# A change to a kernel

A Trainium2 kernel in raw Bass. Each change is traced through the code before it is run; then its result is given, and at the end why.

## The inputs

From the reference program:

~~~python
D_MODEL = 2048
BATCH = 1
SEQ = 256
DEPTH = 1
D_MIX = D_MODEL
D_RWKV = D_MIX // 2
RWKV_HEAD = 64
RWKV_HEADS = D_RWKV // RWKV_HEAD
D_POOL = D_MIX - D_RWKV
POOL_WINDOWS = (2, 4, 8, 16)
N_POOL_GROUPS = len(POOL_WINDOWS)
POOL_GROUP = D_POOL // N_POOL_GROUPS
DECAY_LORA = max(32, int(round(1.8 * D_RWKV ** 0.5 / 32)) * 32)
AAA_LORA = max(32, int(round(1.8 * D_RWKV ** 0.5 / 32)) * 32)
GATE_LORA = max(32, int(round(0.6 * D_RWKV ** 0.8 / 32)) * 32)
RWKV_SPLITS = (D_RWKV, 2 * D_RWKV, 3 * D_RWKV, 3 * D_RWKV + DECAY_LORA, 3 * D_RWKV + DECAY_LORA + AAA_LORA)
N_RWKV_COLS = 3 * D_RWKV + DECAY_LORA + AAA_LORA + GATE_LORA
D_IN = N_RWKV_COLS + D_POOL
D_FF = ((8 * D_MODEL // 3 + 255) // 256) * 256
CONV_WIDTH = 3
N_MOD = 6
RMS_EPS = 1e-6
GN_EPS = 64e-5
L2_EPS = 1e-12
D_CONV = D_MODEL // 2
N_HEADS = 16
N_KV_HEADS = 4
HEAD_DIM = 64
D_ATTN = N_HEADS * HEAD_DIM
D_KV = N_KV_HEADS * HEAD_DIM
WINDOW = 128
BLOCK = 128
ROPE_THETA = 10000.0
EPS = 1e-6
def setup_inputs(seed=0):
    out = dict(first_inputs(seed))
    for name, value in second_inputs(seed + 1).items():
        if name != "x":
            out[name + "_2"] = value
    return out
def setup_inputs(seed=0):
    import zlib
    import numpy as np
    out = dict(_drawn_inputs(seed))
    spreads = {}
    factors = {'a0': 3.887,
     'ln_x_w': 3.633,
     'ln_x_b': 8.0,
     'pool_b': 8.0,
     'conv_b': 7.147,
     'norm_mix_g_2': 2.962,
     'b_gate_2': 8.0,
     'sink_logits_2': 64.0,
     'norm_ffn_g_2': 14.03,
     'ffn_conv_b_2': 13.757,
     'norm_final_g_2': 7.875}
    for name, (base, spread) in spreads.items():
        noise = np.random.default_rng([zlib.crc32(name.encode()), seed]).standard_normal(out[name].shape)
        drawn = base * np.exp(spread * noise) if base else spread * noise
        out[name] = jnp.asarray(drawn.astype(out[name].dtype))
    for name, factor in factors.items():
        out[name] = (out[name] * factor).astype(out[name].dtype)
    return out
~~~

## The kernel

This version passes the check below. Parts that the changes do not touch are left out, as marked.

~~~python
from contextlib import ExitStack
import concourse.bass as bass
from concourse import mybir
ALU = mybir.AluOpType
ACT = mybir.ActivationFunctionType
AX = mybir.AxisListType
F32 = mybir.dt.float32
F32R = mybir.dt.float32r
P = 128
T = 256
DM = 2048
KT = DM // P
HEAD = 64
# ... lines 14 to 20 left out
CH = 64
# ... lines 22 to 24 left out
DKT = 15
# ... lines 26 to 92 left out
C_RES = {"ident": 0, "ones": 128, "headones": 256, "eps": 384, "rms_eps": 384, "gn_eps": 385}
# ... lines 94 to 103 left out
def quarters(s, n, part):
    if s == SEGMENTS - 1:
        return [2 * n + part] if n < SEG_HALVES else []
    first = n + n // 2
    return [first] if part == 0 else [first + 1] if n % 2 else []
# ... lines 109 to 132 left out
def blocks_program(nc, stream, x_in, param_in, lora_in, pool_w_in, pool_inv_in, res_in, wkv_in, att_in, out):
    with ExitStack() as ctx:
# ... lines 135 to 161 left out
        def layout(at=0):
# ... lines 163 to 189 left out
        zmat = rec("zmat", [P, 8, CH])
# ... lines 191 to 195 left out
        state = rec("state", [P, 2, 2, HEAD])
        faded = wssq[:, 0:2 * HEAD].rearrange("p (a n) -> p a n", a=2)
# ... lines 198 to 200 left out
        t2 = rec("t2", [P, 2, T])
# ... lines 202 to 228 left out
        row_norm, twice_norm, key_cols, group_cols = small[:, 26:28], small[:, 28:30], small[:, 0:8], small[:, 8:16]
        head_pair = res[:, 256:384].rearrange("p (h d) -> p h d", h=2)[:, :, 0]
        ident = res[:, 0:128]
# ... lines 232 to 240 left out
        bank = [ctx.enter_context(nc.psum_tensor(f"bank{n}", [P, 512], F32)) for n in range(4)]
        banks4 = ctx.enter_context(nc.psum_tensor("banks4", [P, 4, 512], F32))
        bank += [banks4[:, n] for n in range(4)]
        aux, ada = bank[2], bank[3]
        rstd, rstd_twice = aux[:, T:2 * T], ada[:, T:2 * T]
# ... lines 246 to 262 left out
        kk_cols, kk_wide, kk_scaled = sem("kk_cols"), sem("kk_wide"), sem("kk_scaled")
        gn_cols, gn_wide = sem("gn_cols"), sem("gn_wide")
# ... lines 265 to 272 left out
        inverse_ready = sem("inverse_ready")
        from_state, from_state_out, r_mm, r_ready, u_mm, u_ready = sem("from_state"), sem("from_state_out"), sem("r_mm"), sem("r_ready"), sem("u_mm"), sem("u_ready")
        s_mm, s_ready, y_mm, y_ready = sem("s_mm"), sem("s_ready"), sem("y_mm"), sem("y_ready")
        var_in, var_sum, gn_std, gn_out, mixed = (
            sem("var_in"), sem("var_sum"), sem("gn_std"), sem("gn_out"), sem("mixed"))
        pool_z, pool_mm, pool_out = sem("pool_z"), sem("pool_mm"), sem("pool_out")
        rot_mm, roped, vt_mm, vt_ready = sem("rot_mm"), sem("roped"), sem("vt_mm"), sem("vt_ready")
        score_mm, masked, shifted, expd, divided = sem("score_mm"), sem("masked"), sem("shifted"), sem("expd"), sem("divided")
        av_mm, av_ready = sem("av_mm"), sem("av_ready")
        kk_half, kk_raw, normed_y, convolved = sem("kk_half"), sem("kk_raw"), sem("normed_y"), sem("convolved")
        yahi_ready, ya_ready, merged, small_out = sem("yahi_ready"), sem("ya_ready"), sem("merged"), sem("small_out")
        pt_mm, pt_ready, o_mm, oahi_ready, oa_ready = sem("pt_mm"), sem("pt_ready"), sem("o_mm"), sem("oahi_ready"), sem("oa_ready")
        def tile_bank(t):
            if isinstance(t, tuple):
                return bank[((0, 1, 3, 7) if t[0] == "wout" else (4, 5, 6, 7))[t[1]]][:, :]
            for phase in ("up1", "up2"):
                n = t - FIRST_TILE[phase]
                if 0 <= n < TILES[phase]:
                    return bank[(0, 1, 4, 5)[n % 4]][:, :]
            n = t - FIRST_TILE["wout"]
            if 0 <= n < TILES["wout"]:
                return bank[(0, 1, 3, 7)[n % 4]][:, :]
            n = t - FIRST_TILE["ao"]
            if 0 <= n < TILES["ao"] and n % 4 < 2:
                return bank[(3, 7)[n % 4]][:, :]
            return bank[t % 2][:, :]
        def large_half(t):
            return tile_bank(t)[:, 0:T]
        def small_half(t):
            return tile_bank(t)[:, T:2 * T]
        def pcol(name, n, count=1):
            return par[:, bass.ds(PCOL[name] + n, count)] if not isinstance(n, int) else par[:, PCOL[name] + n:PCOL[name] + n + count]
        def one(t, n):
            if isinstance(n, int):
                return t[:, n]
            return t[:, bass.ds(n, 1)].rearrange("p o n -> p (o n)")
        def col(t, n):
            return t[:, n:n + 1] if isinstance(n, int) else t[:, bass.ds(n, 1)]
        def flat(t):
            return t.rearrange("p a b -> p (a b)")
        def half(e):
# ... lines 314 to 319 stand in the diff
            return t[:, n:n + 2] if isinstance(n, int) else t[:, bass.ds(n, 2)]
        FILLS = ["h1", "mixed", "h2", "u1", "gmix", "u2"]
        SUMS = ["x0", "x1", "x2", "x4", "x5"]
        READ_BEFORE = {"h1": 0, "mixed": 2 * (FIRST_CHUNK["wout"]), "h2": 2 * FIRST_CHUNK["up1"]}
        def make_chain(eng, counter):
            now = {"n": 0, "i": 0, "per": 0, "due": 0}
            def link(ins):
                now["n"] += 1
                ins.then_inc(counter, 1)
                eng.wait_ge(counter, now["n"] + now["per"] * now["i"])
            def enter(i, start, per):
                now["due"] = now["n"] + per
                now["n"] -= per * start
                now["i"], now["per"] = i, per
            def leave(start, times):
                per = now["per"]
                now["n"] += per * start
                assert now["n"] == now["due"], f"{now['n'] - now['due']} links more in the loop's body than said"
                now["n"] += per * (times - 1)
                now["i"], now["per"] = 0, 0
            return link, enter, leave
        block = ctx.enter_context(nc.Block())
        @block.sync
        def _(sp):
            sp.dma_start(par[:], param_in).then_inc(par_loaded, 16)
            sp.dma_start(res[:], res_in).then_inc(res_loaded, 16)
            def load(r):
                static, i, per = r
                dst = raw[:, static % RING].rearrange("p k n -> p (k n)")
                if isinstance(i, int):
                    src = stream[source(static + per * i)]
                else:
                    src = stream[bass.ds(per * i + source(static), 1)].rearrange("o p n -> p (o n)")
                sp.dma_start(dst, src).then_inc(raw_full[static % RING], 16)
            def load_four(phase):
                for n in range(4):
                    r = PLACE[FIRST_CHUNK[phase]] + n
                    freed(r - RING)
                    first, kt = RAW[0] if phase == "lora" else source(r - n), FOUR_ORDER[phase][4 * n]
                    src = stream[first:first + 4, :, kt * P:(kt + 4) * P].rearrange("j p n -> p j n")
                    dst = raw[:, r % RING].rearrange("p (j k) n -> p j (k n)", j=4)
# ... lines 361 to 399 left out
        def _(pe):
# ... lines 401 to 404 left out
            def blocks_product(k, t, blocks, pair, starts, stops, ready=None):
                for n, (b, kt) in enumerate(blocks):
# ... lines 407 to 410 left out
                    nc.tensor.matmul(tile_bank(t), wh, flat(pair[:, kt]), start=starts and n == 0, stop=False)
# ... lines 412 to 441 left out
            def ada_chunk(r, n):
# ... lines 443 to 447 left out
                for g in range(4):
                    mm = nc.tensor.matmul(ada[32 * g:32 * g + 32, :], crep[:, kt], src[:, 512 * g:512 * g + 512],
                                          start=kt == 0, stop=kt == KT - 1, tile_position=(0, 32 * g))
                mm.then_inc(ada_used, 1)
            def ada_turn(n):
                pe.wait_ge(ada_copied, n + 1)
                for b in range(4):
                    mm = nc.tensor.transpose(aux[:, b * P:(b + 1) * P], ada_row[:, b * P:(b + 1) * P], ident)
                mm.then_inc(ada_turned, 1)
            def stat(name):
# ... lines 458 to 470 left out
                token_sums(aux, ((ssq, one_col), (ft[:, 1], one_col))).then_inc(stat_ready, 1)
            def spread(dst, cols, signal):
                for b in range(2):
                    mm = nc.tensor.transpose(dst[:, b * P:(b + 1) * P], cols[:, b:b + 1].to_broadcast([P, P]), ident)
# ... lines 475 to 495 left out
            def lora_decay(j):
                if j >= 2:
                    pe.wait_ge(lora_out, 4 * (j - 2) + 4)
                for p in range(2):
                    for c in range(2):
                        d = (2 * j + p) * P + 64 * c
                        for w in range(2):
                            mm = nc.tensor.matmul(work[2 * (j % 2) + w][half(c), p * T:(p + 1) * T], lora_w[half(w), 0, d:d + 64],
                                                  lora_x[half(w), 0], start=True, stop=True, tile_position=(64 * w, 64 * c))
# ... lines 505 to 514 left out
            def hold(signal, value):
                pe.wait_ge(signal, value)
                pe.sem_inc(pe_held, 1)
            def products_step(g):
                hold(prep_done, g + 1)
                for j in range(4):
                    p, hh = j // 2, j % 2
                    for w in range(2):
                        for q in range(2):
                            rows, m = half(q), 4 * q + j
                            for e in range(2):
                                c = 2 * hh + e
                                dst = work[m // 2][half(e), (m % 2) * 256 + w * 128:(m % 2) * 256 + w * 128 + 128]
                                mm = nc.tensor.matmul(dst, bk[rows, p, w, c * CH:(c + 1) * CH],
                                                      ar[rows, p, c].rearrange("p a t -> p (a t)"), start=True, stop=True,
                                                      tile_position=(64 * q, 64 * e))
                            if hh == 1 and w == 1:
                                mm.then_inc(products, 1)
            def turn_step(g):
                pe.wait_ge(products_masked, 4 * g + 4)
                hold(token_shifted, LORA_CHUNKS + 6 + 6 * g)
                for n in range(12):
                    ph, w = n // 3, n % 3
                    p, hh = ph // 2, ph % 2
                    cols = slice(hh * P, hh * P + P)
                    dst = work[n // 4][:, (n % 4) * P:(n % 4 + 1) * P]
                    if w == 2:
                        mm = nc.tensor.matmul(dst, vraw[:, p, cols], centring[:], start=True, stop=True)
                    else:
                        mm = nc.tensor.transpose(dst, bk[:, p, w, cols], ident)
                    if n % 4 == 3:
                        mm.then_inc(turned, 1)
            def pairs(level, order):
                for ks in order:
                    for j in range(2):
                        for k in ks:
                            for e in range(2):
                                yield 2 * k + j, k, e, half_of(k, level, e)
# ... lines 553 to 555 left out
            def z_step(g, level):
                hold(level_ready, 6 * g + level + 1)
                if level == 0:
                    for m in range(8):
                        for e in range(2):
                            mm = nc.tensor.matmul(work[3][half(e), m * CH:(m + 1) * CH], bm[half(e), 0, m], eye[half(e), :],
                                                  start=True, stop=True, tile_position=(64 * e, 64 * e))
                else:
                    hold(level_done, 5 * g + level)
                    if level == 1:
                        hold(tok_ready, 3 * g + 3)
                    for m, k, e, t in pairs(level, PAIRS[level % 2]):
                        dst, cols = level_tile(k, level, m % 2)
                        mm = nc.tensor.matmul(dst[half(t), cols], bm[half(e), level % 2, m], tinvt[half(e), m], start=True,
                                              stop=True, tile_position=(64 * e, 64 * t))
                mm.then_inc(level_z, 1)
            def t_step(g, level):
                hold(level_zs, 5 * g + level)
                if level > 1:
                    hold(inverse_ready, 10 * g + 2 * level - 2)
                if level < 5:
                    for m, k, e, t in pairs(level, PAIRS[level % 2]):
                        dst, cols = level_tile(k, level, m % 2)
                        mm = nc.tensor.matmul(dst[half(e), cols], tinv[half(t), m], zmat[half(t), m], start=True,
                                              stop=True, tile_position=(64 * t, 64 * e))
                    mm.then_inc(level_t, 1)
                for m, k, e, t in pairs(level, ((0, 1), (3, 2))):
                    new = half_of(k, level + 1, e)
                    at = 128 * (k // 2) + CH * (m % 2)
                    mm = nc.tensor.matmul(work[2 if t == new else 3][half(new), at:at + CH], zmat[half(t), m], tinv[half(t), m],
                                          start=True, stop=True, tile_position=(64 * t, 64 * new))
                mm.then_inc(level_t, 1)
            def rows_of(c):
                hh, e = c // 2, c % 2
                return 64 * e, [(4 * q + 2 * p + hh, p, q, 2 * p + hh) for p in range(2) for q in range(2)]
            def av_step(g):
                hold(level_zs, 5 * g + 5)
                for hh in range(2):
                    for q in range(2):
                        for e in range(2):
                            for p in range(2):
                                at = (2 * hh + q) * CH
                                to = half_of(p, 0, e)
                                mm = nc.tensor.matmul(work[e][half(to), at:at + CH], nb[half(e), 4 * q + 2 * p + hh, 2],
                                                      tok[half(e), 2 * p + hh, 2, half(q)], start=True, stop=True,
                                                      tile_position=(64 * e, 64 * to))
                mm.then_inc(av_mm, 1)
            def r_step(g, c):
                hold(s_ready, 3 * g + c)
                for m, p, q, ph in rows_of(c)[1]:
                    to = half_of(p, 0, c % 2)
                    mm = nc.tensor.matmul(work[q][half(to), 256:256 + CH], ar[half(q), p, c, 0], state[half(q), c % 2, p],
                                          start=True, stop=True, tile_position=(64 * q, 64 * to))
                mm.then_inc(r_mm, 1)
                for p in range(2):
                    for q in range(2):
                        at = 2 * CH * c + p * CH
                        mm = nc.tensor.matmul(work[2][half(q), at:at + CH], state[half(q), c % 2, p], ar[half(q), p, c, 1],
                                              start=True, stop=True, tile_position=(64 * q, 64 * q))
                mm.then_inc(from_state, 1)
            def u_step(g, c):
                e = c % 2
                if c == 0:
                    hold(inverse_ready, 10 * g + 10)
                    hold(av_ready, g + 1)
                else:
                    hold(r_ready, 3 * g + c)
                for q in range(2):
                    for p in range(2):
                        at = half_of(p, 0, e)
                        src = av[half(at), 0, 0, q] if c == 0 else rs[half(at), e, q]
# ... lines 627 to 636 stand in the diff
                        cols = slice(64 * q, 64 * q + 64)
# ... lines 638 to 648 stand in the diff
                        for m, _, q, ph in heads[2 * p:2 * p + 2]:
                            rows = slice(64 * q, 64 * q + 64)
                            dst = work[3][rows, p * T + c * CH:p * T + (c + 1) * CH]
                            lhs = tok[e:e + 64, ph, 2, rows] if values is None else values[e:e + 64, 2 * p + q]
# ... lines 653 to 658 stand in the diff
            def head_columns(src):
# ... lines 660 to 671 stand in the diff
                if g == NGROUP - 1:
                    pe.wait_ge(mod_ready, 6)
                else:
                    pe.wait_ge(kk_scaled, g + 2)
# ... lines 676 to 685 stand in the diff
                head_columns(flat(t2[:])).then_inc(kk_sum, 1)
            def bonus_step(i):
                pe.wait_ge(bonus_in, i + 1)
                if i:
                    pe.wait_ge(gn_out, i)
                head_sum(t1).then_inc(bonus_sum, 1)
            def recurrence_step(n, g):
                first = {0: (products_step, ()), 1: (z_step, (0,)), 2: (t_step, (1,)), 3: (t_step, (2,)),
                         4: (t_step, (3,)), 5: (t_step, (4,)), 6: (t_step, (5,)), 7: (u_step, (0,)),
                         8: (r_step, (1,)), 10: (u_step, (2,)), 11: (r_step, (3,)), 13: (var_step, ())}
                then = {1: (z_step, (1,)), 2: (z_step, (2,)), 3: (z_step, (3,)), 4: (z_step, (4,)),
                        5: (z_step, (5,)), 6: (av_step, ()), 8: (u_step, (1,)), 9: (r_step, (2,)), 11: (u_step, (3,))}
                (first if g == NGROUP - 1 else then)[14] = (var_spread, ())
                states = {(7, 1): 0, (9, 0): 1, (10, 1): 2}
                for part, steps in ((0, first), (1, then)):
                    if (n, part) == (1, 0):
                        turn_step(g)
                    if n in steps:
                        step, more = steps[n]
# ... lines 705 to 712 stand in the diff
                h = wkv_half(s, q // 2)
                k = 2 * FIRST_CHUNK["wkv"] + h
                t = FIRST_TILE["wkv"] + h // 2
                if h % 2 == 0 and q % 2 == 0:
                    tile_wait(t, 0, 0)
                if q % 2 == 0:
                    pe.wait_ge(lo_ready, k + 1)
                blocks = [(b, 8 * (h % 2) + b) for b in range(4 * (q % 2), 4 * (q % 2) + 4)]
                mm = blocks_product(k, t, blocks, act2, q % 4 == 0, q % 4 == 3)
                if q % 2 == 1:
                    mm.then_inc(half_used, 1)
            def opening():
                ada_chunk(ADA_PLACE[0], ADA0)
                for n in range(OPEN_FIRST, 16):
                    full_half("wkv", n, 0, 0, free=n < OPEN_FIRST + 4)
                    for j in LORA_AT.get(n, ()):
                        if j == 0:
                            pe.wait_ge(lora_loaded, 16)
                            pe.wait_ge(lora_act, 1)
                            pe.wait_ge(tile_sum, 4)
                        lora_decay(j)
                    if n == 6:
                        pe.wait_ge(lora_act, 3)
                    if 6 <= n <= 9:
                        lora_gate(n - 6)
                    for a in (1, 2) if n == OPEN_FIRST else (n,):
                        ada_chunk(ADA_PLACE[a], ADA0 + a)
                    if n == 6:
                        kk_step(0)
                    if n == 8:
                        kk_spread(0)
                    if n == 14:
                        bonus_step(0)
            def pool_step(j):
                pe.wait_ge(pool_z, j + 1)
                if j == 0:
                    pe.wait_ge(pool_loaded, 32)
                if j == 3:
                    pe.wait_ge(pool_out, 2)
                for d in range(2):
                    for k in range(2):
                        mm = nc.tensor.matmul(work[j % 3][:, d * T:(d + 1) * T], pool_w[:, j, k, d], mix[:, NR + 2 * j + k],
                                              start=k == 0, stop=k == 1)
                mm.then_inc(pool_mm, 1)
            def segment(s):
                last = s == SEGMENTS - 1
                for n in range(16):
                    steps = recurrence_step(n, s - 1)
                    for part in range(2):
                        for q in quarters(s, n, part):
                            quarter(s, q)
                        if part == 1 and n % 2 == 0 and not last:
                            for a in (n, n + 1):
                                ada_chunk(ADA_PLACE[KT * s + a], ADA0 + KT * s + a)
                        next(steps)
                        if n == 10 and part == 0 and not last:
# ... lines 769 to 822 left out
            for s in range(2):
                for p in range(2):
                    mm = nc.tensor.transpose(work[1][:, s * 256 + p * P:s * 256 + (p + 1) * P],
                                             qkv[:, 10 + p, s * P:(s + 1) * P], ident)
            mm.then_inc(vt_mm, 1)
            branches(1)
            def attend(n, i, kv):
# ... lines 830 to 833 left out
                if n == 1:
# ... lines 835 to 839 left out
                    for b in range(2):
                        for c in range(2):
                            for e in range(2):
                                at = b * P + 64 * c
                                mm = nc.tensor.matmul(work[1 + e][half(c), b * T:(b + 1) * T], qr[half(e), at:at + 64],
                                                      qkv[half(e), 8 + kv], start=True, stop=True, tile_position=(64 * e, 64 * c))
                                if b == 1 and c == 1:
                                    mm.then_inc(score_mm, 1)
                if n == 4:
                    pe.wait_ge(divided, j + 1)
                    for e in range(2):
                        for b in range(2):
                            for s in range(2):
                                mm = nc.tensor.transpose(work[1 + e][:, s * T + b * P:s * T + (b + 1) * P],
                                                         prob[:, e, b, s * P:(s + 1) * P], ident)
# ... lines 855 to 893 left out
        def _(act):
# ... lines 895 to 907 left out
            def std(name):
                act.wait_ge(stat_ready, SUMS.index(name) + 1)
                nc.scalar.activation(row_norm, aux[:, 0:2], ACT.Sqrt, bias=rms_eps, scale=1.0 / DM).then_inc(std_ready, 1)
# ... lines 911 to 936 left out
            nc.scalar.activation(crep[:], par[:, 0:KT].unsqueeze(2).to_broadcast([P, KT, 32]), ACT.Silu).then_inc(crep_ready, 1)
# ... lines 938 to 1000 left out
            def keys_out(g):
                act.wait_ge(av_mm, g + 1)
                nc.scalar.activation(av[:].rearrange("p e h q t -> p e (h q t)"), banks4[:, 0:2, 0:256], ACT.Copy).then_inc(av_ready, 1)
            def state_part(g, c):
                act.wait_ge(from_state, 3 * g + c)
                act.wait_ge(mixed, g)
                nc.scalar.activation(t2[:, :, c * CH:(c + 1) * CH], work[2][:, 2 * CH * c:2 * CH * (c + 1)].rearrange("p (a t) -> p a t", a=2),
                                     ACT.Copy).then_inc(from_state_out, 1)
            def variance_in(g):
                act.wait_ge(y_ready, g + 1)
                nc.scalar.activation(flat(zmat[:]), flat(t2[:]), ACT.Square).then_inc(var_in, 1)
            def group_std(g):
                act.wait_ge(var_sum, g + 1)
                nc.scalar.activation(group_cols, aux[:, 0:8], ACT.Sqrt, bias=gn_eps, scale=1.0 / HEAD).then_inc(gn_std, 1)
            def group_affine(g):
                act.wait_ge(gn_out, 1 + g)
                for p in range(2):
                    nc.scalar.activation(t2[:, p], t2[:, p], ACT.Identity, scale=pcol("ln_w", p + 2 * g), bias=pcol("ln_b", p + 2 * g))\
                        .then_inc(normed_y, 1)
            def decay_out(i):
                act.wait_ge(cumulated, i + 1)
                nc.scalar.activation(flat(ep[:]), flat(en[:]), ACT.Exp, scale=-EXP_HALF).then_inc(decays, 1)
                nc.scalar.activation(flat(ea[:]), flat(ea[:]), ACT.Exp, scale=-EXP_HALF).then_inc(decays, 1)
                act.wait_ge(decays, 2 + 3 * i)
                nc.scalar.activation(flat(en[:]), flat(en[:]), ACT.Exp, scale=EXP_HALF).then_inc(decays, 1)
            def square_keys(i):
                act.wait_ge(kk_raw, i + 1)
                nc.scalar.activation(flat(t2[:]), flat(kk), ACT.Square).then_inc(kk_sq, 1)
            def key_norm(i):
                act.wait_ge(kk_sum, i + 1)
                nc.scalar.activation(key_cols, aux[:, 0:8], ACT.Sqrt).then_inc(kk_norm, 1)
# ... lines 1032 to 1046 left out
            def segment(s):
                g, last = s - 1, s == SEGMENTS - 1
                for n in range(0 if s else OPEN_FIRST, 17):
# ... lines 1050 to 1071 left out
                    if last and n == 1:
                        act.dma_start(pool_w[:].rearrange("p g a b n -> p (g a b n)"), pool_w_in).then_inc(pool_loaded, 16)
                        act.dma_start(flat(pool_inv[:]), pool_inv_in).then_inc(pool_loaded, 16)
# ... lines 1075 to 1212 left out
            nc.scalar.activation(flat(vtok[:]), work[1][:, :], ACT.Copy).then_inc(vt_ready, 1)
            branches(1)
            def attend(n, i, kv):
# ... lines 1216 to 1224 left out
                if n == 4:
                    for e in range(2):
# ... lines 1227 to 1230 left out
                        nc.scalar.activation(flat(pt[:, 2 * e:2 * e + 2]), work[1 + e][:, :], ACT.Copy).then_inc(pt_ready, 1)
# ... lines 1232 to 1271 left out
        def _(dve):
# ... lines 1273 to 1295 left out
            def reciprocal_std(name):
                dve.wait_ge(std_ready, SUMS.index(name) + 1)
                nc.vector.reciprocal(row_norm, row_norm).then_inc(rows_ready, 1)
# ... lines 1299 to 1341 left out
            nc.vector.scalar_tensor_tensor(out=centring[:], in0=headones, scalar=-1.0 / HEAD, in1=ident, op0=ALU.mult, op1=ALU.add)\
                .then_inc(derived, 1)
            dve.wait_ge(derived, 4)
            def mod_columns(n):
                dve.wait_ge(ada_turned, n + 1)
                src = aux[:, :].rearrange("p (b g r) -> p g b r", b=4, g=4)[:, :, :, 0]
# ... lines 1348 to 1354 left out
            mod_columns(0)
            mod_columns(1)
            norm_scale(0, 1, "norm1_g")
            reciprocal_std("x0")
            spread_done("x0")
            cut_lo(0)
            cut_lo(1)
            fill_lo("h1", lambda n: col(gs[:, 0], n), 0, phase="lora")
            def token_shift(dst, t, mu):
                nc.vector.scalar_tensor_tensor(out=dst[:, 1:T], in0=joined[:, t % 2, 0:T - 1], scalar=mu, in1=dst[:, 1:T],
                                               op0=ALU.mult, op1=ALU.add).then_inc(token_shifted, 1)
            def join_first(j):
                if j >= 2:
                    dve.wait_ge(token_shifted, j - 1)
                join(joined[:, j % 2], "lora", j, four=True)
            def lora_shifted(j):
                dve.wait_ge(scaled, j + 1)
                token_shift(lora_x[:, j], j, pcol("mu", j))
            join_first(0)
            join_first(1)
            lora_shifted(0)
            join_first(2)
            lora_shifted(1)
            join_first(3)
            lora_shifted(2)
            def preparation(n, i):
                late = 1 if i else 0
                if n == 1:
                    if i == 0:
                        dve.wait_ge(lora_out, 4)
                        dve.wait_ge(wkv_loaded, 16)
                        link(nc.vector.tensor_copy(eye_pair.rearrange("p (m t) -> p m t", m=2), eye.unsqueeze(1).to_broadcast([P, 2, CH])))
                    for p in range(2):
                        ins = nc.vector.tensor_tensor_scan(en[:, p], scanmask, one(mix, p + 2 * i), 0.0, ALU.mult, ALU.add)
                        link(ins)
                    nc.vector.tensor_tensor(ea[:], en[:], kept(mix, 2 * i), ALU.subtract).then_inc(cumulated, 1)
                if n == 4 + 2 * late:
                    dve.wait_ge(token_shifted, LORA_CHUNKS + 2 + 6 * i)
                    nc.vector.tensor_scalar(kk[:, 0], kraw[:, 0], pcol("k_k", 2 * i), None, ALU.mult).then_inc(kk_half, 1)
                    dve.wait_ge(kk_half, i + 1)
                    nc.vector.tensor_scalar(kk[:, 1], kraw[:, 1], pcol("k_k", 2 * i + 1), None, ALU.mult).then_inc(kk_raw, 1)
# ... lines 1396 to 1402 stand in the diff
                    for p in range(2):
                        link(nc.vector.tensor_scalar(t1[:, p], one(aa, p + 2 * i), pcol("k_a", p + 2 * i), col(om_ka, p + 2 * i),
                                                     ALU.mult, ALU.add))
                    link(nc.vector.tensor_tensor(t1, t1, kraw[:], ALU.mult))
                if n == 9 + late:
                    dve.wait_ge(kk_wide, i + 1)
                    nc.vector.tensor_tensor(kk, kk, aux[:, :].rearrange("p (a t) -> p a t", a=2), ALU.mult).then_inc(kk_scaled, 1)
                    dve.wait_ge(kk_scaled, i + 1)
                    dve.wait_ge(decays, 3 * i + 3)
                    link(nc.vector.tensor_tensor(bk[:, :, 1], t1, en[:], ALU.mult))
                    link(nc.vector.tensor_tensor(bk[:, :, 0], kk, kept(aa, 2 * i), ALU.mult))
                    link(nc.vector.tensor_tensor(bk[:, :, 0], bk[:, :, 0], en[:], ALU.mult))
                if n == 10 + late:
                    link(nc.vector.scalar_tensor_tensor(out=t1[:, 0], in0=rraw[:, 0], scalar=pcol("r_k", 2 * i), in1=t1[:, 0],
                                                        op0=ALU.mult, op1=ALU.mult))
                    nc.vector.scalar_tensor_tensor(out=t1[:, 1], in0=rraw[:, 1], scalar=pcol("r_k", 2 * i + 1), in1=t1[:, 1],
                                                   op0=ALU.mult, op1=ALU.mult).then_inc(bonus_in, 1)
                if n == 14:
                    chunks = "p a (c t) -> p (a c) t"
                    arv = ar[:].rearrange("p a c w t -> p (a c) w t")
                    link(nc.vector.tensor_tensor(arv[:, :, 1], rraw[:].rearrange(chunks, c=4), ep[:].rearrange(chunks, c=4), ALU.mult))
                    link(nc.vector.scalar_tensor_tensor(out=arv[:, :, 0], in0=kk.rearrange(chunks, c=4), scalar=-1.0,
                                                        in1=ea[:].rearrange(chunks, c=4), op0=ALU.mult, op1=ALU.mult))
                    nc.vector.tensor_copy(dc[:].rearrange("p a c -> p (a c)"), ep[:].rearrange(chunks, c=4)[:, :, CH - 1])\
                        .then_inc(prep_done, 1)
            def bonus_value(i):
                dve.wait_ge(bonus_sum, i + 1)
                dve.wait_ge(token_shifted, LORA_CHUNKS + 6 + 6 * i)
                nc.vector.tensor_tensor(bv, aux[:, :].rearrange("p (a t) -> p a t", a=2), vraw[:], ALU.mult).then_inc(bonus_added, 1)
            def masked_products(g):
                for done, b in enumerate((0, 2, 1, 3)):
                    dve.wait_ge(products, 4 * g + done + 1)
                    nc.vector.tensor_tensor(nb[:, 2 * b:2 * b + 2].rearrange("p m (v w) t -> p (m v) (w t)", v=2),
                                            work[b][:, :].rearrange("p (m x) -> p m x", m=4),
                                            prodmask.unsqueeze(1).to_broadcast([P, 4, 128]), ALU.mult).then_inc(products_masked, 1)
            eyes = eye.unsqueeze(1).to_broadcast([P, 8, CH])
            eye_pairs = eye_pair.unsqueeze(1).unsqueeze(1).to_broadcast([P, 2, 2, 2 * CH])
            def mats(b):
                return b[:, :].rearrange("p (m t) -> p m t", m=8)
            def level_start(g):
                dve.wait_ge(level_ready, 6 * g + 1)
                link(nc.vector.tensor_tensor(tinv[:, 0:4], bm[:, 0, 0:4], eyes[:, 0:4], ALU.add))
                for e in range(2):
                    link(nc.vector.tensor_tensor(tinv[half(1 - e), 4:8], bm[half(e), 0, 4:8], eyes[half(e), 4:8], ALU.add))
                dve.wait_ge(level_z, 6 * g + 1)
                nc.vector.tensor_tensor(tinvt[:], mats(work[3]), eyes, ALU.add).then_inc(level_done, 1)
            def level_copy(g, level):
                dve.wait_ge(level_z, 6 * g + level + 1)
                nc.vector.tensor_tensor(four_pairs(zmat), level_out(level), eye_pairs, ALU.add).then_inc(level_zs, 1)
            def r_out(g, c):
                dve.wait_ge(r_mm, 3 * g + c)
                nc.vector.tensor_tensor(rs[:, c % 2], banks4[:, 0:2, 256:256 + CH], av[:, c % 2, c // 2], ALU.add).then_inc(r_ready, 1)
            def u_out(g, c):
                rows = half(c % 2)
                dve.wait_ge(u_mm, 4 * g + c + 1)
                nc.vector.tensor_copy(us[rows].rearrange("p (a q) t -> p a (q t)", a=2), banks4[rows, 0:2, 0:2 * CH])\
                    .then_inc(u_ready, 1)
            def s_out(g, c):
                dve.wait_ge(s_mm, 3 * g + c + 1)
                for p in range(2):
                    fresh, fade = work[2][:, p * HEAD:(p + 1) * HEAD], dc[:, p, c:c + 1]
                    new = state[:, (c + 1) % 2, p]
                    if c == 0:
                        ins = nc.vector.tensor_scalar(new, fresh, fade, None, ALU.mult)
                    else:
                        ins = nc.vector.scalar_tensor_tensor(out=new, in0=fresh, scalar=fade, in1=faded[:, p], op0=ALU.mult,
                                                             op1=ALU.add)
                ins.then_inc(s_ready, 1)
            def fade(g, c):
                dve.wait_ge(s_ready, 3 * g + c)
                for p in range(2):
                    ins = nc.vector.tensor_scalar(faded[:, p], state[:, c % 2, p], dc[:, p, c:c + 1], None, ALU.mult)
                link(ins)
            def y_out(g):
                dve.wait_ge(y_mm, 4 * g + 4)
                outputs = work[3][:, :].rearrange("p (a t) -> p a t", a=2)
                link(nc.vector.tensor_copy(t2[:, :, 0:CH], outputs[:, :, 0:CH]))
                dve.wait_ge(from_state_out, 3 * g + 3)
# ... lines 1481 to 1487 stand in the diff
            def finish_group(g):
                dve.wait_ge(normed_y, 2 * g + 2)
                link(nc.vector.tensor_tensor(t2[:], t2[:], bv, ALU.add))
                nc.vector.tensor_tensor(kept(mix, 2 * g), t2[:], kept(g_sb, 2 * g), ALU.mult).then_inc(mixed, 1)
            def recurrence(n, g):
                if n == 0:
                    masked_products(g)
                if n == 1:
                    level_start(g)
                    level_copy(g, 1)
                if 2 <= n <= 5:
                    level_copy(g, n)
                if n == 7:
                    u_out(g, 0)
                    s_out(g, 0)
                    fade(g, 1)
                if n == 8:
                    u_out(g, 1)
                if n == 9:
                    s_out(g, 1)
                    fade(g, 2)
                    r_out(g, 2)
                if n == 10:
                    u_out(g, 2)
                    s_out(g, 2)
                if n == 11:
                    u_out(g, 3)
                if n == 12:
                    y_out(g)
                if n == 13:
                    normalise(g)
                if n == (14 if g == NGROUP - 1 else 15):
                    scale_group(g)
                if n == (14 if g == NGROUP - 1 else 16):
                    finish_group(g)
            def joined_tile(s, m):
                t = FIRST_TILE["wkv"] + wkv_tile(s, m)
                pooled = m - 6 if s == 0 else m + 2
                kept_whole = s == SEGMENTS - 1 or m >= 6
                dve.wait_ge(half_used, 2 * FIRST_CHUNK["wkv"] + 2 * wkv_tile(s, m) + 2)
                halves = tile_bank(t).rearrange("p (h t) -> p t h", h=2)
# ... lines 1529 to 1536 left out
            def segment(s):
                last = s == SEGMENTS - 1
                for n in range(0 if s else OPEN_FIRST, 17):
# ... lines 1540 to 1555 left out
                    if s == 0 and 6 <= n <= 9:
                        j = n - 6
                        dve.wait_ge(lora_mm, 5 + j)
                        link(nc.vector.tensor_copy(flat(g_sb[:, 2 * j:2 * j + 2]), work[j][:, :]))
# ... lines 1560 to 1733 left out
            nc.vector.reciprocal(twice_norm, twice_norm).then_inc(twice_rows, 1)
# ... lines 1735 to 1786 left out
            def attend(n, i, kv):
# ... lines 1788 to 1794 left out
                if n == 1:
                    for e in range(2):
# ... lines 1797 to 1799 left out
                        nc.vector.scalar_tensor_tensor(out=flat(prob[:, e]), in0=work[1 + e][:, :], scalar=HEAD ** -0.5, in1=band,
# ... lines 1801 to 1803 left out
                    sink = pcol("sink", 8 * kv + 2 * i, 2).unsqueeze(2).to_broadcast([P, 2, 2])
# ... lines 1805 to 1808 left out
                if n == 3:
                    dve.wait_ge(expd, 5 * j + 5)
                    link(nc.vector.tensor_tensor(small[:, 12:16], small[:, 12:16], small[:, 8:12], ALU.add))
                    link(nc.vector.reciprocal(small[:, 12:16], small[:, 12:16]))
# ... lines 1813 to 1839 left out
            with dve.Fori(0, 4) as i:
                enter(i, 0, 8)
                for n in range(8):
# ... lines 1843 to 1845 left out
                    part = (n // 2) % 2
                    dve.wait_ge(small_out, n + 1 + 8 * i)
                    nc.vector.tensor_tensor(yb[:, 2 * part + n % 2], large_half(t), prob[:, part, n % 2], ALU.add)\
                        .then_inc(tile_sum, 1)
                    dve.wait_ge(tile_sum, t + 1 + 8 * i)
                    link(nc.vector.tensor_tensor(yb[:, 2 * part + n % 2], yb[:, 2 * part + n % 2], one(gates[:, :, n % 2], ct),
                                                 ALU.mult))
                    if n % 2 == 1:
                        nc.vector.tensor_tensor(ft[:, part], yb[:, 2 * part], yb[:, 2 * part + 1], ALU.add).then_inc(merged, 1)
                        dve.wait_ge(ahi_ready, 16 * FILLS.index("gmix") + n // 2 + 1 + 4 * i)
                        nc.vector.tensor_tensor(one(gated2[:, :, 1], ct), ft[:, part], one(gated2[:, :, 0], ct).bitcast(F32), ALU.subtract)\
# ... lines 1857 to 1872 left out
            for q in range(4):
                nc.vector.tensor_tensor(x[:, 4 * q:4 * q + 4], x[:, 4 * q:4 * q + 4],
                                        rstd.unsqueeze(1).to_broadcast([P, 4, T]), ALU.mult).then_inc(xnew, 1)
        @block.gpsimd
        def _(pool):
# ... lines 1878 to 1898 left out
            def levels(g):
                pool.wait_ge(products_masked, 4 * g + 4)
                for level in range(6):
# ... lines 1902 to 1904 left out
                    mask = cw[:, 256 + CH * level:256 + CH * (level + 1)].unsqueeze(1).to_broadcast([P, 8, CH])
# ... lines 1906 to 1912 left out
            for j in range(NPOOL):
# ... lines 1914 to 1922 left out
                link(nc.gpsimd.tensor_tensor(dst[:, :, 16:16 + T], src[:, :, 16:16 + T],
                                             pool_inv[:, j].unsqueeze(1).to_broadcast([P, 2, T]), ALU.mult))
# ... lines 1925 to 1936 left out
def _down_chunks(w):
# ... lines 1938 to 1941 left out
    for c in range(3):
        part = t[:, :, DKT * c:DKT * c + DKT]
        m = part.shape[2]
        out[:, c, :, 0:min(m, 8)] = part[:, :, 0:8]
        out[:, c, :, 8:8 + m - 8] = part[:, :, 8:m]
# ... lines 1947 to 1950 left out
def _constants():
# ... lines 1952 to 1961 left out
    half = HEAD // 2
# ... lines 1963 to 1973 left out
def kernel(**inputs):
# ... lines 1975 to 1987 left out
    cols = np.concatenate([np.arange(64 * h, 64 * h + 64) for h in order])
    q0 = 3 * DR
    q8 = _chunks(w_in2[:, q0:q0 + DR][:, cols])
# ... lines 1991 to 1994 left out
    wa = _chunks(np.concatenate([a["w_out_a_2"][0], a["w_o_attn_2"][0][cols]], 0))
# ... lines 1996 to 2004 left out
    at = 0
# ... lines 2006 to 2052 left out
~~~

## The check

Each version is built for the chip and then run in the instruction-level simulator with its race detector on. The run must end, and the outputs must be finite and agree with the reference within bounds. A version can fail by a data race, a semaphore race, a deadlock, NaN or inf, wrong values, a read of memory that it has not written, or a refusal by the build. The simulator fills memory that was never written with NaN and refuses most reads of bytes that still belong to an earlier tile.

## Change 1, to the kernel above

~~~diff
--- before.py
+++ after.py
@@ -314,6 +314,8 @@
             return slice(64 * e, 64 * e + 64)
         def level_out(level):
             return banks4[:, 0:2, 0:256].rearrange("p b (s x) -> p b s x" if level % 2 else "p b (s x) -> p s b x", s=2)
+        def by_head(t):
+            return t.rearrange("p a (b n) -> p (a b) n", n=HEAD)
         def four_pairs(t):
             return t[:].rearrange("p (a b m) t -> p a b (m t)", a=2, b=2)
         def kept(t, n):
@@ -627,10 +629,7 @@
                         mm = nc.tensor.matmul(work[p][half(e), q * CH:(q + 1) * CH], tinv[half(at), 4 * q + 2 * p + c // 2], src,
                                               start=True, stop=True, tile_position=(64 * at, 64 * e))
                 mm.then_inc(u_mm, 1)
-            def s_step(g, c):
-                hold(u_ready, 4 * g + c + 1)
-                if c:
-                    hold(from_state_out, 3 * g + c)
+            def s_products(g, c):
                 e, heads = rows_of(c)
                 for keys, values, pair in ((1, None, 0), (0, us, 0), (1, None, 1), (0, us, 1)):
                     for m, p, q, ph in heads[2 * pair:2 * pair + 2]:
@@ -638,11 +637,8 @@
                         rhs = tok[e:e + 64, ph, 2, cols] if values is None else values[e:e + 64, 2 * p + q]
                         mm = nc.tensor.matmul(work[2][cols, p * HEAD:(p + 1) * HEAD], tok[e:e + 64, ph, keys, cols], rhs,
                                               start=values is None, stop=values is not None, tile_position=(e, 64 * q))
-                mm.then_inc(s_mm, 1)
-            def y_step(g, c):
-                hold(u_ready, 4 * g + c + 1)
-                if c == 0:
-                    hold(av_ready, g + 1)
+                    yield mm
+            def y_products(g, c):
                 e, heads = rows_of(c)
                 for p in range(2):
                     for values in (None, us):
@@ -653,6 +649,23 @@
                             mm = nc.tensor.matmul(dst, lhs, nb[e:e + 64, m, 3 if values is None else 1],
                                                   start=values is None, stop=values is not None,
                                                   tile_position=(e, 64 * q))
+                        yield mm
+            def s_step(g, c):
+                hold(u_ready, 4 * g + c + 1)
+                if c:
+                    hold(from_state_out, 3 * g + c)
+                else:
+                    hold(av_ready, g + 1)
+                outputs = y_products(g, c - 1) if c else iter(())
+                for mm in s_products(g, c):
+                    y_last = next(outputs, None)
+                mm.then_inc(s_mm, 1)
+                if c:
+                    y_last.then_inc(y_mm, 1)
+            def y_step(g, c):
+                hold(u_ready, 4 * g + c + 1)
+                for mm in y_products(g, c):
+                    pass
                 mm.then_inc(y_mm, 1)
             def head_sum(src):
                 return nc.tensor.matmul(aux[:, :], headones, flat(src[:, :]), start=True, stop=True)
@@ -660,12 +673,9 @@
                 for j in range(4):
                     mm = nc.tensor.matmul(aux[:, 2 * j:2 * j + 2], src[:, j * P:(j + 1) * P], head_pair, start=True, stop=True)
                 return mm
-            def spread_heads(cols):
+            def spread_heads(spread_out):
                 for j in range(4):
-                    for h in range(2):
-                        mm = nc.tensor.matmul(aux[HEAD * h:HEAD * h + HEAD, j * P:(j + 1) * P],
-                                              cols[:, 2 * j + h:2 * j + h + 1].to_broadcast([P, HEAD]), ident,
-                                              start=True, stop=True, tile_position=(0, HEAD * h))
+                    mm = nc.tensor.transpose(aux[:, j * P:(j + 1) * P], spread_out[:, j * P:(j + 1) * P], ident)
                 return mm
             def var_step(g):
                 pe.wait_ge(var_in, g + 1)
@@ -676,10 +686,10 @@
                 head_columns(flat(zmat[:])).then_inc(var_sum, 1)
             def var_spread(g):
                 pe.wait_ge(gn_cols, g + 1)
-                spread_heads(group_cols).then_inc(gn_wide, 1)
+                spread_heads(flat(zmat[:])).then_inc(gn_wide, 1)
             def kk_spread(i):
                 pe.wait_ge(kk_cols, i + 1)
-                spread_heads(key_cols).then_inc(kk_wide, 1)
+                spread_heads(flat(zmat[:] if i else t2[:])).then_inc(kk_wide, 1)
             def kk_step(i):
                 pe.wait_ge(kk_sq, i + 1)
                 pe.wait_ge(mod_ready, i + 2)
@@ -705,8 +715,8 @@
                         step(g, *more)
                     if (n, part) in states:
                         s_step(g, states[n, part])
-                        y_step(g, states[n, part])
                     if (n, part) == (12, 0):
+                        y_step(g, 2)
                         y_step(g, 3)
                     yield part
             def quarter(s, q):
@@ -1396,7 +1406,8 @@
                 if n == 7 + 2 * late:
                     dve.wait_ge(kk_norm, i + 1)
                     link(nc.vector.tensor_scalar(key_cols, key_cols, L2_EPS, None, ALU.max))
-                    nc.vector.reciprocal(key_cols, key_cols).then_inc(kk_cols, 1)
+                    link(nc.vector.reciprocal(key_cols, key_cols))
+                    nc.vector.tensor_copy(zmat[:] if i else by_head(t2), key_cols.unsqueeze(2).to_broadcast([P, 8, HEAD])).then_inc(kk_cols, 1)
                 if n == 8:
                     if i == 0:
                         dve.wait_ge(lora_out, 16)
@@ -1481,7 +1492,8 @@
                 nc.vector.tensor_tensor(t2[:, :, CH:T], t2[:, :, CH:T], outputs[:, :, CH:T], ALU.add).then_inc(y_ready, 1)
             def normalise(g):
                 dve.wait_ge(gn_std, g + 1)
-                nc.vector.reciprocal(group_cols, group_cols).then_inc(gn_cols, 1)
+                link(nc.vector.reciprocal(group_cols, group_cols))
+                nc.vector.tensor_copy(zmat[:], group_cols.unsqueeze(2).to_broadcast([P, 8, HEAD])).then_inc(gn_cols, 1)
             def scale_group(g):
                 dve.wait_ge(gn_wide, g + 1)
                 nc.vector.tensor_tensor(flat(t2[:]), flat(t2[:]), aux[:, :], ALU.mult).then_inc(gn_out, 1)
~~~

### Trace

1. The diff, hunk by hunk.
 - `by_head` is new: it views [P,2,256] as [P,8,64].
 - `s_step` loses its body to the generator `s_products` (bank `work[2]`), and `y_step` to `y_products` (bank `work[3]`).
 - The new `s_step(g,c)` runs `y_products(g,c-1)` between its own pieces. The `av_ready` hold moves from `y_step` to `s_step(0)`.
 - `spread_heads` becomes four full transposes into `aux`.
 - `var_spread` reads `zmat`; `kk_spread` reads `zmat`, or `t2` for i=0.
 - The schedule drops `y_step` after each `s_step` and adds `y_step(g,2)` at (12,0).
 - `preparation` and `normalise` each gain a link and a broadcast copy into `zmat` or `t2`.

2. Do the generators pair up? `s_products` yields once per tuple of four, after two matmuls. `y_products` yields once per (p, values), also four times. At c=1 the sequence is s pair, y pair, four times over. `mm` is the last s matmul and `y_last` the fourth y yield, so neither is None. At c=0 `outputs` is empty, `y_last` is None, and `if c` skips it. The counts agree.

3. `y_mm` for one g: `s_step(1)` gives one for y0, `s_step(2)` one for y1, then `y_step(2)` and `y_step(3)` one each. That makes 4, and `y_out` waits `4 * g + 4`. `s_mm` stays at three. All increments ride on PE matmuls, which the Trainium skill's TensorE page says start and complete in program order, so the last count covers every y product.

4. Is `us` overwritten before a delayed read? y0 reads `us[0:64]` during `s_step(1)` at (9,0). The next writer of that half is `u_out(g,2)`, which waits `u_mm` 4g+3, issued at (10,0) after y0. y1 reads half 1 in `s_step(2)` at (10,1); `u_out(3)` waits `u_mm` from (11,1). y2 reads half 0 at (12,0), whose next writer is `u_out(g+1,0)`, after a later PE matmul. All three are ordered by PE completion and the DVE wait.

5. Are the other operands present? y1 needs `u_ready` 4g+2 and `s_step(2)` holds 4g+3. y0 needs 4g+1 and `s_step(1)` holds 4g+2. `u_step(0)` already holds `av_ready` g+1 and `inverse_ready` 10g+10, so `work[3]` was evacuated and `tok` was read safely before any y product. `nb` is rewritten only by `masked_products(g+1)`, behind the next products.

6. Accumulation flags: y starts and stops each (p,c) group within two pairs, and s does the same in another bank. Does interleaving open two groups in one bank and quadrant? For y the q=0 and q=1 groups use partitions 0-63 and 64-127. For s, pair 0 closes before pair 1 opens. Each `start` therefore clears only bits of finished groups.

7. Row tiles in one bank: s(c) uses row 64*(c%2) into `work[2]`, while y(c-1) uses the other row tile into `work[3]`, so the interleaving keeps banks separate. y0 to y1 is separated by `r_ready` before `u_step(2)`. y1 to y2 is separated by `r_ready` 3g+3 before `u_step(3)`. Between y2 and y3 stands only `hold(u_ready, 4 * g + 4)`, set by `u_mm` of `u_step(3)`, which precedes y2. y2 writes `work[3]` from row tile 0 and y3 from row tile 64, same quadrants, adjacent in the queue. The skill's PSUM page says two row tiles writing one bank × quadrant at once raise a collision. On the overlap: y2's last q=0 matmul is followed by its q=1 matmul, then by y3's q=0 matmul. PE order fixes the data order, and the bytes differ (c=2 against c=3 columns). Whether the detector treats this queue order as a conflict is not shown. The exposure stays open.

8. `pe_held`: the holds of `s_step` and `y_step` per g fall from 10 to 8. No printed line waits on `pe_held`; its declaration is left out.

9. The spread's layout: old column 2j+h filled `aux[64h:64h+64, j*P..]`. The new `zmat[:, 2j+h, :]` holds that column in 64 places, so block j transposed gives partitions 64h.. the same values. `by_head` gives index 4a+b, and flat block j covers heads 2j and 2j+1. The transpose target [P,128] in `aux` is fp32, within one bank, and from SBUF. The broadcast copy is SBUF to SBUF and legal.

10. `zmat` hazards in `preparation` n=9 with i≥1: the last PE reader is `t_step(g,5)` at n=6, and DVE has waited `u_mm` at n=7. The PE read is signalled by `kk_wide`, which DVE awaits at n=10 before `y_ready` at 12. ACT's Square into `zmat` waits on `y_ready`, so it follows the read.

11. In `normalise`, `zmat` was read by `head_columns`, then `var_sum`, `group_std` and `gn_std` lead to the DVE copy. PE reads after `gn_cols`. The next overwrite, `level_copy(g+1,1)`, follows `scale_group`'s `gn_wide` wait.

12. For i=0 `t2` is written by ACT's Square and read by PE (`kk_sum`), then `key_norm` and `kk_norm` let DVE overwrite it. PE reads after `kk_cols`; `state_part(0,1)` comes long after, behind `kk_wide` and `prep_done`. Every byte is written by the copy before the read.

13. Added links: `link` waits for the reciprocal before the copy, which closes the same-engine read-after-write. These calls use Python integer groups, and `enter` in the printed loop takes its own body only. `by_head(t2)` calls `rearrange` without `[:]`; the return type of `rec` is left out, and nothing printed rejects it.

14. Weighing: counts, buffers and layout all close. The riskiest new adjacency is y2 directly before y3 in `work[3]` from different row tiles. It is ordered by the PE queue alone, with disjoint columns; if the detector models row-tile collisions, the failure would be a bank conflict. The riskiest new shared buffer is `zmat`, closed by `kk_wide` and `gn_wide`. A pass is somewhat more likely.

Verdict before the run: it passes the check (chance of passing: 66 in 100).

### Result

The version failed with a data race.

~~~text
PsumBankConflict: PSUM bank conflict (core 0): PE WRITE(banks4) and the earlier PE WRITE(banks4) both use PSUM bank 7, partitions 0-31, and nothing orders them: the earlier instruction is PE instruction #1214 and engine PE is only synchronized with PE instructions through #1199. PSUM collision: two Tensor Engine matmuls from different row tiles (stationary operands at SBUF partitions 0 and 64, tiling mode 64x64) write the same PSUM bank quadrant (partitions 0-63 and 0-63) without ordering. The PE array runs different row tiles of one tiling mode concurrently; on trn2 this is NRT error 1004 (PSUM_COLLISION) at 4 or more fp32 columns per matmul and silently wrong sums at 1-2 columns.
Prior Instruction I-2029 :  PE Matmult out=[dt.float32@banks4_set+1920:[[2048, 64], [1, 64]]] in=[dt.float32@nb_58_set+832:[[2048, 64], [1, 64]], dt.float32@us_65_set+128:[[256, 64], [1, 64]]] start_tensor_calc=False stop_tensor_calc=True tile_size=(64, 64) tile_position=(0, 0) 
Current Instruction I-2033 :  PE Matmult out=[dt.float32@banks4_set+1728:[[2048, 64], [1, 64]]] in=[dt.float32@nb_58_set+131520:[[2048, 64], [1, 64]], dt.float32@tok_62_set+98944:[[1536, 64], [1, 64]]] start_tensor_calc=True stop_tensor_calc=False tile_size=(64, 64) tile_position=(64, 0) 
~~~

## Trying a fix

Step 7 names it: y2's last q=0 matmul, bank offset 1920-1536=384, tile (0, 0), precedes y3's first, offset 192, tile (64, 0), in bank 7. The added `y_step(g, 2)` lacks a completion wait before `y_step(g, 3)`; a wait on `y_mm` supplies it.

~~~diff
--- before.py
+++ after.py
@@ -718,4 +718,5 @@
                     if (n, part) == (12, 0):
                         y_step(g, 2)
+                        pe.wait_ge(y_mm, 4 * g + 3)
                         y_step(g, 3)
                     yield part
~~~

By then `y_mm` has received one increment each from y0, y1 and y2, so 4 * g + 3 means y2 has completed; y3's increment comes only after the wait. The earlier row-tile switches, y0 to y1 and y1 to y2, are covered by `r_ready`. The count is reachable, so no deadlock arises. The remaining risk is a fault in the later `zmat` spreads or in left-out lines, which the first stop could have hidden. Chance of passing: 86 in 100.

The patched version passed the check.

The run confirms that completion of y2 before y3 starts is enough for the whole program to pass; the patched version was not run on a chip. The wait on `y_mm` cures the fault and keeps the interleaved products, the `zmat` spreads and the new place of y2. It gives up the overlap of y2's tail with y3. The other uses of `y_products`, inside `s_step`, are kept apart from their neighbours in `work[3]` by the `r_ready` waits, so no other printed place needs mending.

## Why change 1 failed

The deciding rule is in the message and on the Trainium skill's PSUM page: different row tiles must not write one bank and quadrant at once, and software must order them. These matmuls are 64 columns wide, so on a chip such a collision is reported as error 1004; this version was not run on one.

Before the change, y2 ran at `(10, 1)`, ahead of `u_step(g, 3)` at `(11, 1)`. The wait for `u_ready` in front of y3 therefore covered y2 as well.

The trace in hindsight. Step 7 found the exact pair and did not decide it. It wrote "PE order fixes the data order, and the bytes differ", and left "Whether the detector treats this queue order as a conflict is not shown". Neither point is a defence. The PSUM page it cited makes bank and quadrant the unit, and leaves ordering between row tiles to software. TensorE's program order lets matmuls of different row tiles overlap while still ending in order.

The step had also shown that `hold(u_ready, 4 * g + 4)` reaches back only to `u_step(3)`, so no semaphore covered y2. With 64 columns per matmul that was enough to forecast a failure. Step 14 then reduced the matter to "if the detector models row-tile collisions".

The other separations in step 7 hold: `r_ready` waits lie between y0 and y1 and between y1 and y2. The patched version leaves them as they were and passed. The counts in steps 2 and 3 also recount correctly, and so do those of step 8 for `s_step` and `y_step`.

To carry over. When matmul steps of alternating row tiles are moved, check for each neighbouring pair of one tiling mode on one PSUM bank and quadrant that a wait between them depends on completion of the earlier one, or that an explicit drain stands between them. Queue order and disjoint columns do not suffice.
